# A change to a kernel

A Trainium2 kernel in raw Bass. Each change is traced through the code before it is run; then its result is given, and at the end why.

## The inputs

From the reference program:

~~~python
D_MODEL = 1024
BATCH = 1
SEQ = 512
DEPTH = 2
GRID_W = 64
CTX_LEN = 256
HEAD_DIM = 64
N_GROUPS = 4
MIX_WIDTH = D_MODEL
GROUP_WIDTH = MIX_WIDTH // N_GROUPS
GROUP_HEADS = GROUP_WIDTH // HEAD_DIM
Q_BLOCK = 128
ROPE_THETA = 10000.0
NORM_EPS = 1e-6
NEG_INF = -1e30
GQA_KV_HEADS = 2
MLA_Q_RANK = D_MODEL // 4
MLA_KV_RANK = D_MODEL // 8
MLA_NOPE_DIM = 64
MLA_ROPE_DIM = 32
MLA_V_DIM = GROUP_WIDTH // GROUP_HEADS
RWKV_DECAY_LORA = 64
RWKV_ICLR_LORA = 64
RWKV_GATE_LORA = 160
RWKV_GN_EPS = 64e-5
SWA_KV_HEADS = 2
WINDOW = 128
D_FF = 4 * D_MODEL
A_COLS = GROUP_WIDTH + 2 * GQA_KV_HEADS * HEAD_DIM
B_COLS = MLA_Q_RANK + MLA_KV_RANK + MLA_ROPE_DIM
C_COLS = 3 * GROUP_WIDTH + RWKV_DECAY_LORA + RWKV_ICLR_LORA + RWKV_GATE_LORA
D_COLS = GROUP_WIDTH + 2 * SWA_KV_HEADS * HEAD_DIM
IN_COLS = A_COLS + B_COLS + C_COLS + D_COLS
IN_CUTS = (A_COLS, A_COLS + B_COLS, A_COLS + B_COLS + C_COLS)
kernel_name = 'hybrid_parallel_group_flow_block'
~~~

The reference program's inputs, by name, type and shape:

~~~text
x: float32 [1, 512, 1024]
c: float32 [1, 1024]
ctx: float32 [1, 256, 1024]
c_ctx: float32 [1024]
w_mod: float32 [2, 1024, 6144]
b_mod: float32 [2, 6144]
g_pre_mix: float32 [2, 1024]
g_post_mix: float32 [2, 1024]
g_pre_mlp: float32 [2, 1024]
g_post_mlp: float32 [2, 1024]
w_in: float32 [2, 1024, 2496]
gqa_q_norm: float32 [2, 64]
gqa_k_norm: float32 [2, 64]
mla_q_norm: float32 [2, 256]
mla_kv_norm: float32 [2, 128]
mla_w_uq: float32 [2, 256, 384]
mla_w_ukv: float32 [2, 128, 512]
rwkv_mu: float32 [2, 1056]
rwkv_w0: float32 [2, 2, 256]
rwkv_w2: float32 [2, 2, 64, 256]
rwkv_a0: float32 [2, 2, 256]
rwkv_a2: float32 [2, 2, 64, 256]
rwkv_k_k: float32 [2, 2, 256]
rwkv_k_a: float32 [2, 2, 256]
rwkv_r_k: float32 [2, 4, 64]
rwkv_g2: float32 [2, 160, 256]
rwkv_ln_w: float32 [2, 256]
rwkv_ln_b: float32 [2, 256]
swa_sink: float32 [2, 4]
w_out: float32 [2, 1024, 1024]
w_mlp1: float32 [2, 1024, 4096]
w_mlp2: float32 [2, 4096, 1024]
~~~

## The kernel

This version passes the check below. Parts that the changes do not touch are left out, as marked.

~~~python
from contextlib import ExitStack
import concourse.bass as bass
from concourse import mybir
import numpy as np
ALU = mybir.AluOpType
ACT = mybir.ActivationFunctionType
AX = mybir.AxisListType
F32 = mybir.dt.float32
BF16 = mybir.dt.bfloat16
ds = bass.ds
P = 128
DM = 1024
KT = DM // P
LAT = 512
CTX = 256
TOK = LAT + CTX
NBL, NBC = LAT // P, CTX // P
NB = NBL + NBC
DEPTH = 2
NZ = 20
NMOD = 48
SLOTS = 4
SLAB = 1024
FFG = 4
F_IN = NMOD // SLOTS
F_OUT = F_IN + NZ // SLOTS
F_MLP = F_OUT + KT // SLOTS
FILLS = F_MLP + 2 * FFG * KT // SLOTS
# ... lines 29 to 56 left out
def backbone(nc, xT_d, cT_d, pcol_d, constf_d, constm_d, rope_d, wmask_d, wmod_d, win_d, wout_d, w1_d, w2_d,
             uq_d, ukv_d, w2a2_d, g2_d, ln_d, smask_d, out_d):
    with ExitStack() as ctx:
# ... lines 60 to 65 left out
        zT = sb("zT", NZ * TOK)
        slab = sb("slab", SLOTS * SLAB)
# ... lines 68 to 77 left out
        bon = sb("bon", NB * 4)
# ... lines 79 to 82 left out
        zv = zT[:, :].rearrange("p (k t) -> p k t", k=NZ)
# ... lines 84 to 97 left out
        vB, vA = wv(W_VB, NB, 256), wv(W_VA, NB, P)
        vD = wv(W_VD, 8, P)
        rope = wv(W_ROPE, 4, LAT)
        wmask = wv(W_WMASK, NBL, 384)
# ... lines 102 to 105 left out
        mix = hT[:, :].rearrange("p (b f) -> p b f", b=NB)
# ... lines 107 to 110 left out
        rs = zv[:, NZ - 1, :]
        uS = wv(W_U, 9, TOK)
        kd, gtok = wv(W_KD, 4, TOK), wv(W_G, NB, 256)
        lnw, lnb = wv(W_LN, 256), wv(W_LN + 256, 256)
        nkk, bh, cs = zv[:, 0:4, :], zv[:, 4:8, :], zv[:, 15:19, :]
        vtok = zT[:, 8 * TOK:10 * TOK].rearrange("p (b f) -> p b f", b=NB)
        bonus_in = zv[:, R_K:R_K + 2, :]
        yrev = zT[:, R_K * TOK:(R_K + 2) * TOK].rearrange("p (b f) -> p b f", b=NB)
# ... lines 119 to 142 left out
        s_slab = [sem(f"s_slab{q}") for q in range(SLOTS)]
        s_tile = [sem(f"s_tile{q}") for q in range(SLOTS)]
        s_silu = sem("s_silu")
        s_modps = sem("s_modps")
        s_modrow = sem("s_modrow")
        s_modT = sem("s_modT")
        s_gain = sem("s_gain")
        s_sq = sem("s_sq")
# ... lines 151 to 156 left out
        s_ev = sem("s_ev")
        s_ev2 = sem("s_ev2")
# ... lines 159 to 175 left out
        s_S = sem("s_S")
        s_nm = sem("s_nm")
        s_P = sem("s_P")
        s_es = sem("s_es")
        s_T = sem("s_T")
        s_pta = sem("s_pta")
        s_ptd = sem("s_ptd")
        s_O = sem("s_O")
        s_on = sem("s_on")
# ... lines 185 to 202 left out
        s_E, s_AR, s_BK, s_V = pair("s_E"), pair("s_AR"), pair("s_BK"), pair("s_V")
        s_pre, s_msk, s_tti, s_tok = pair("s_pre"), pair("s_msk"), pair("s_tti"), pair("s_tok")
        s_X, s_Xm, s_Tp, s_Tu = pair("s_X"), pair("s_Xm"), pair("s_Tp"), pair("s_Tu")
        s_W, s_Wt, s_kv, s_kve = pair("s_W"), pair("s_Wt"), pair("s_kv"), pair("s_kve")
        s_U, s_Us, s_dS, s_Sn, s_y, s_ye = pair("s_U"), pair("s_Us"), pair("s_dS"), pair("s_Sn"), pair("s_y"), pair("s_ye")
# ... lines 208 to 211 left out
        def streams(l):
            return ((NBL, 0), (NBC, NBL)) if l < DEPTH - 1 else ((NBL, 0),)
        SCAN = ((NBC, NBL), (NBL, 0))
# ... lines 215 to 240 left out
        def _(sp):
            sp.dma_start(cT[:, :], cT_d).then_inc(s_const, 16)
            sp.dma_start(pcol[:, :].rearrange("p (l n) -> p l n", l=DEPTH),
                         pcol_d.rearrange("l p n -> p l n")).then_inc(s_const, 16)
            sp.dma_start(kf[:, :], constf_d).then_inc(s_const, 16)
            used = [0]
# ... lines 247 to 253 stand in the diff
                used[0] += n // SLOTS
            for l in range(DEPTH):
                stream(wmod_d, l * NMOD, NMOD)
                if l == 0:
                    for k in range(KT):
                        sp.dma_start(xv[:, k, :], xT_d[:, k, :]).then_inc(s_x, 16)
                    sp.dma_start(zT[:, 0:NKM * P], constm_d).then_inc(s_maskraw, 16)
                stream(win_d, l * NZ, NZ)
                stream(wout_d, l * KT, KT)
                with sp.Fori(0, FFG) as i:
# ... lines 264 to 270 stand in the diff
                used[0] += 4 * FFG
            sp.wait_ge(s_xup, DEPTH * 2 * KT)
            sp.dma_start(out_d, xv[:, :, 0:LAT]).then_inc(s_out, 16)
            sp.wait_ge(s_out, 16)
# ... lines 275 to 280 stand in the diff
                    pool.dma_start(dst, src).then_inc(s_atab, 16)
                pool.memset(vD[:, 0, :], 0.0)
                pool.memset(vD[:, 5, :], 0.0).then_inc(s_pads, 1)
                pool.wait_ge(s_pair, 12 * l + 2)
                pool.memset(zv[:, D_V, 0:P], 0.0)
                pool.memset(zv[:, D_V, P + LAT:TOK], 0.0).then_inc(s_pads, 1)
                pool.wait_ge(s_pair, 12 * (l + 1))
# ... lines 288 to 294 stand in the diff
                                                (smask, smask_d))):
                    pool.dma_start(dst, src).then_inc(s_rtab, 16)
                zr = zv[:, R_R:NZ, :]
                for k in range(9):
                    pool.tensor_tensor(uS[:, k, 1:TOK - 1], zr[:, k, 0:TOK - 2], zr[:, k, 2:TOK], ALU.add)
                    ch.link(pool.tensor_copy(uS[:, k, 0:1], zr[:, k, 1:2]))
                    pool.tensor_copy(uS[:, k, LAT - 1:LAT], zr[:, k, LAT - 2:LAT - 1])
                    pool.tensor_copy(uS[:, k, LAT:LAT + 1], zr[:, k, LAT + 1:LAT + 2])
# ... lines 303 to 312 left out
                step0 = NB * l
                for n, b0 in SCAN:
                    with pool.Fori(0, n) as i:
                        ch.enter(i, 2)
                        for g in range(2):
                            r = G[g]
# ... lines 319 to 325 stand in the diff
                            pool.tensor_copy(r["vs"], zT[:, ds(vof + 8 * TOK, 256)]).then_inc(s_V[g], 1)
# ... lines 327 to 333 stand in the diff
                            pool.tensor_tensor(r["tt"], r["tt"], ident.unsqueeze(1).to_broadcast([P, 4, P]),
                                               ALU.add).then_inc(s_tti[g], 1)
                        ch.leave(n)
                    step0 = step0 + n
        @block.scalar
        def _(act):
            nc_ = nc.scalar
            def par(l, name, k=0):
                return pcol[:, l * NPC + PC[name] + k:l * NPC + PC[name] + k + 1]
            act.wait_ge(s_const, 48)
            nc_.activation(silu[:, :], cT[:, :], ACT.Sigmoid).then_inc(s_silu, 1)
            def squares(l, which, src):
                t = TOK if which == 0 or l < DEPTH - 1 else LAT
                if which == 1:
                    act.wait_ge(s_ev, 60 * l + 28)
                if which == 3:
                    act.wait_ge(s_ev2, 32 * (l + 1))
                if which == 2:
                    act.wait_ge(s_xup, 8 * (2 * l + 1))
                if which == 0 and l:
                    act.wait_ge(s_xup, 16 * l)
                for k in range(KT):
                    nc_.activation(sq[:, k, 0:t], src[:, k, 0:t], ACT.Square).then_inc(s_sq, 1)
            def root(n, t):
                act.wait_ge(s_ms, n + 1)
                nc_.activation(rs[:, 0:t], rs[:, 0:t], ACT.Sqrt).then_inc(s_rt, 1)
            def shifted(l, which):
                for k in range(KT):
                    act.wait_ge(s_xn, 16 * l + (8 if which == 2 else 0) + k + 1)
                    for s, a, b in segs(l, which == 2):
                        ins = nc_.activation(hv[:, k, a:b], hv[:, k, a:b], ACT.Identity,
                                             scale=gv[:, which, k, s:s + 1],
                                             bias=mv[:, (24 if which == 2 else 0) + k, s:s + 1])
# ... lines 367 to 373 stand in the diff
                squares(l, 0, xv)
                root(4 * l, TOK)
                shifted(l, 0)
# ... lines 377 to 386 stand in the diff
                    act.wait_ge(s_pss, 5 * l + n + 1)
                    nc_.activation(work[:, W_P + n * TOK:W_P + (n + 1) * TOK], ps[:, bank * 512:bank * 512 + TOK],
                                   ACT.Sqrt, scale=1.0 / width, bias=eps[:, 0:1]).then_inc(s_prt, 1)
                for n in range(12):
                    act.wait_ge(s_pair, 12 * l + n + 1)
                    o = (n % 2) * 3072
# ... lines 393 to 406 left out
                act.wait_ge(s_roped, 11 * l + 1)
                nc_.activation(kB[64:96], zv[64:96, R_MISC, :].unsqueeze(1).to_broadcast([32, 4, TOK]),
                               ACT.Copy).then_inc(s_krc, 1)
                act.wait_ge(s_roped, 11 * (l + 1))
                for n, b0 in streams(l):
                    nk = NB if b0 == 0 else NBC
# ... lines 413 to 419 stand in the diff
                        def exps(h):
                            act.wait_ge(s_nm, it * 12 + (h + 1))
                            masked = h >= 8 and b0 == 0
                            w = 640 if masked else nk * P
                            if h >= 2:
                                act.wait_ge(s_T, it * 12 + (h - 1))
                            src = prob[:, h % 2, 0:w] if masked else ps[:, (h % 2) * 1024:(h % 2) * 1024 + w]
                            nc_.activation(prob[:, h % 2, 0:w], src, ACT.Exp, bias=small[:, h:h + 1],
                                           accum_out=small[:, 16 + h:17 + h]).then_inc(s_P, 1)
# ... lines 429 to 431 left out
                        def turned(h):
# ... lines 433 to 435 left out
                            w = LAT if nk == NB else P
                            nc_.activation(probT[:, h % 2, 0:w], ps[:, 2048:2048 + w], ACT.Copy).then_inc(s_pta, 1)
# ... lines 438 to 451 left out
                for n in range(12):
                    act.wait_ge(s_rp, 12 * l + n + 1)
                    o = (n % 2) * 1024
                    if n < 2:
                        ins = nc_.activation(vtok[:, :, n * P:(n + 1) * P],
                                             ps[:, o:o + TOK].rearrange("p (b f) -> p b f", b=NB), ACT.Copy)
# ... lines 458 to 478 left out
                nc_.activation(bon[:, :], ps[:, 3584:3584 + NB * 4], ACT.Copy).then_inc(s_bon, 1)
                act.wait_ge(s_prep, 5 * l + 5)
                step0 = NB * l
                for n, b0 in SCAN:
                    with act.Fori(0, n) as i:
                        it = i + step0
# ... lines 485 to 493 stand in the diff
                                               cs[:, 2 * g + f, ds(off, P)].rearrange("p (c t) -> p c t", c=2),
                                               ACT.Exp, scale=-DECAY)
                            nc_.activation(r["ei"], cs[:, 2 * g:2 * g + 2, ds(off, P)], ACT.Exp,
                                           scale=DECAY).then_inc(s_E[g], 1)
                        for g in range(2):
                            r = G[g]
                            act.wait_ge(s_pre[g], it * 4 + 3)
                            nc_.activation(r["tok"], ps[:, g * 2048:g * 2048 + TOK].rearrange("p (a b) -> p a b", a=3),
# ... lines 502 to 508 stand in the diff
                                ins = nc_.activation(r["akv"][:, 2 * half:2 * half + 2, :],
                                                     own[:, :, 64 * half:64 * half + 64], ACT.Copy)
                            ins.then_inc(s_kve[g], 1)
                        for g in range(2):
                            r = G[g]
# ... lines 514 to 527 stand in the diff
                                if g == 0:
                                    dst = hT[64 * c:64 * c + 64, ds(bof * 1024 + 512, 256)]
                                else:
                                    dst = zT[64 * c:64 * c + 64, ds(bof * 256 + R_K * TOK, 256)]
                                for half in range(2):
                                    o = g * 2048 + (512 if half else 1024)
                                    src = ps[64 * c:64 * c + 64, o:o + 256].rearrange("p (h s i) -> p h s i", h=2, s=2)
                                    ins = nc_.activation(dst.rearrange("p (h i) -> p h i", h=4)[:, half::2, :],
                                                         src[:, :, slot, :], ACT.Copy)
                            ins.then_inc(s_ye[g], 1)
                    step0 = step0 + n
                nbk = NB if l < DEPTH - 1 else NBL
                act.wait_ge(s_rout, 2 * l + 1)
                nc_.activation(small[:, 48:48 + 4 * nbk], small[:, 48:48 + 4 * nbk], ACT.Sqrt).then_inc(s_rt, 1)
                for f in range(KT):
                    act.wait_ge(s_ot, KT * l + f + 1)
                    t = nbk * P
                    nc_.activation(oT[:, f, 0:t], ps[:, (f % 2) * 1024:(f % 2) * 1024 + t], ACT.Copy).then_inc(s_ote, 1)
# ... lines 546 to 552 stand in the diff
                root(4 * l + 1, t)
                squares(l, 2, xv)
# ... lines 555 to 563 stand in the diff
                root(4 * l + 3, t)
        @block.vector
        def _(dve):
            ch = Chain(dve, s_dve)
            V = nc.vector
            def pars(l, name, n, k=0):
# ... lines 570 to 596 left out
            for l in range(DEPTH):
# ... lines 598 to 612 left out
                dve.sem_inc(s_modT, 1)
# ... lines 614 to 635 left out
                    V.tensor_tensor(dst, x, tmp, ALU.add).then_inc(s_roped, 1)
                dve.wait_ge(s_paire, 12 * (l + 1))
                for n, b0 in streams(l):
                    nk = NB if b0 == 0 else NBC
                    win = b0 == 0
                    with dve.Fori(0, n) as i:
# ... lines 642 to 648 stand in the diff
                                dve.wait_ge(s_T, it * 12 + (h - 1))
                                V.tensor_tensor(prob[:, h % 2, 0:384], ps[:, o:o + 384],
                                                work[:, ds(i * 384 + W_WMASK, 384)], ALU.add)
                                ch.link(V.tensor_copy(prob[:, h % 2, 384:640], ps[:, o + 512:o + TOK]))
                                src = prob[:, h % 2, 0:640]
                            nm = small[:, h:h + 1]
# ... lines 655 to 660 left out
                        def turned(h):
                            dve.wait_ge(s_T, it * 12 + (h + 1))
                            if h >= 2:
                                dve.wait_ge(s_O, it * 12 + (h - 1))
                            a = LAT if win else P
                            n_ = P if h >= 8 or not win else CTX
# ... lines 667 to 673 stand in the diff
                            ch.link(V.reciprocal(sm, sm))
                            dve.wait_ge(s_O, it * 12 + (h + 1))
                            grp, hh = h // 4, h % 4
                            col = (0, 256, 768)[grp] + hh * 64
                            half = (hh % 2) if grp == 1 else hh // 2
                            o = 3072 + (h % 2) * 512 + half * 64
                            V.tensor_scalar(hT[:, ds(i * 1024 + (b0 * 1024 + col), 64)], ps[:, o:o + 64], sm, None,
                                            ALU.mult).then_inc(s_on, 1)
# ... lines 682 to 726 left out
                dve.sem_inc(s_prep, 1)
                step0 = NB * l
                for n, b0 in SCAN:
                    with dve.Fori(0, n) as i:
                        it = i + step0
                        ch.enter(i, 2 * (1 + 2))
                        for g in range(2):
                            r = G[g]
# ... lines 735 to 741 stand in the diff
                                                          src.rearrange("p (c t) -> p c t", c=2),
                                                          r["ep"][:, f, :, lo[j]:lo[j] + 64], ALU.mult)
                            ins.then_inc(s_AR[g], 1)
                        for g in range(2):
                            r = G[g]
                            m2 = mask(g, 0, 2).unsqueeze(1).to_broadcast([P, 4, 256])
# ... lines 748 to 781 left out
                        for k in range(2):
                            for g in range(2):
# ... lines 784 to 789 left out
                                V.tensor_tensor(r["u"][rows].rearrange("p (b j) i -> p b (j i)", b=2),
                                                banks2(g * 2048, P)[rows],
                                                r["uv"][rows].rearrange("p (b c) -> p b c", b=2),
                                                ALU.add).then_inc(s_Us[g], 1)
                            for g in range(2):
                                r = G[g]
                                c = k if g == 0 else 1 - k
                                end = 64 if g == 0 else 0
                                dve.wait_ge(s_dS[g], it * 2 + (k + 1))
# ... lines 799 to 805 stand in the diff
                        ch.leave(n)
# ... lines 807 to 813 stand in the diff
                v4 = vt.rearrange("p b (h i) -> p b h i", h=4)
                tmp = wv(W_SCR, NB, 256)[:, 0:nbk, :]
                t4 = tmp.rearrange("p b (h i) -> p b h i", h=4)
                mean = small[:, 72:72 + 4 * nbk]
                var = small[:, 48:48 + 4 * nbk]
# ... lines 819 to 839 left out
                post(l, 1)
                pre(l, 2)
                t = TOK if l < DEPTH - 1 else LAT
                for k in range(KT):
                    ins = V.memset(yT[:, k, 0:t], 0.0)
# ... lines 845 to 858 stand in the diff
            def mm(out, lhsT, rhs, start=True, stop=True):
                return pe.matmul(out, lhsT, rhs, start=start, stop=stop)
            fills = [0]
            def product(rhs, o, q, i, t):
                pe.wait_ge(s_slab[q], i * 16 + 16 * (fills[0] + 1))
# ... lines 864 to 878 left out
            pe.wait_ge(s_silu, 2)
            pe.wait_ge(s_const, 48)
            for l in range(DEPTH):
                t = TOK if l < DEPTH - 1 else LAT
                nbk = t // P
# ... lines 884 to 890 stand in the diff
                            k = 2 * q + j
                            ins = mm(ps[0:2, 3584:4096], silu[:, 2 * k:2 * k + 2],
# ... lines 893 to 899 stand in the diff
                pe.wait_ge(s_modT, l + 1)
                ssq(l, 0)
                pe.wait_ge(s_h, 16 * l + 8)
                with pe.Fori(0, NZ // SLOTS) as i:
# ... lines 904 to 912 stand in the diff
                for n, (first, cnt, mat, bank) in enumerate(((0, 1, bd, 0), (1, 1, bd, 2), (2, 1, bd, 4), (3, 2, ones, 6),
# ... lines 914 to 920 stand in the diff
                        for j in range(cnt):
                            ins = mm(ps[:, bank * 512 + a:bank * 512 + b], mat,
                                     work[:, (first + j) * TOK + a:(first + j) * TOK + b], j == 0, j == cnt - 1)
                    ins.then_inc(s_pss, 1)
                pe.wait_ge(s_prt, 5 * (l + 1))
                def turn(n, tile):
                    o = (n % 2) * 3072
                    for b in range(NB):
# ... lines 929 to 972 left out
                pe.wait_ge(s_pads, 2 * (l + 1))
                for n, b0 in streams(l):
                    win = b0 == 0
                    nk = NB if win else NBC
                    with pe.Fori(0, n) as i:
# ... lines 978 to 986 stand in the diff
                                q, k, rows = qb[0:96, hh, :], kB[:, hh, :], slice(0, 96)
                            else:
                                rows = slice(64 * (hh // 2), 64 * (hh // 2) + 64)
                                q = (qa, None, qd)[grp][rows, hh % 2, :]
                                k = zv[:, (A_K, None, D_K)[grp], :]
                            if win and grp == 2:
                                if hh == 0:
                                    pe.wait_ge(s_kw, i + (NBL * l + 1))
                                mm(ps[:, o:o + 384], q, kwin[rows, :])
                            elif win:
                                mm(ps[:, o:o + LAT], q, k[rows, 0:LAT])
# ... lines 998 to 1016 stand in the diff
                            if grp == 2 and win:
                                kb = [0, 1, 2, NBL, NBL + 1]
                            for j, b in enumerate(kb):
                                if grp == 0:
                                    v = vA[:, b, :]
                                elif grp == 1:
                                    v = vB[:, b, (hh // 2) * P:(hh // 2) * P + P]
                                elif win and j < 3:
                                    v = work[:, ds(i * P + (W_VD + j * P), P)]
                                else:
                                    v = vD[:, b + 2, :]
# ... lines 1028 to 1034 stand in the diff
                            turns(h)
# ... lines 1036 to 1042 stand in the diff
                for n in range(12):
                    if n >= 2:
                        pe.wait_ge(s_rpe, 12 * l + n - 1)
                    o = (n % 2) * 1024
                    if n < 2:
                        for b in range(NB):
# ... lines 1049 to 1069 left out
                for b in range(NB):
# ... lines 1071 to 1073 left out
                ins.then_inc(s_bonps, 1)
                pe.wait_ge(s_bon, l + 1)
                pe.wait_ge(s_prep, 5 * l + 5)
                step0 = NB * l
                for n, b0 in SCAN:
                    with pe.Fori(0, n) as i:
# ... lines 1080 to 1089 stand in the diff
                            ins.then_inc(s_pre[g], 1)
                            for s, h, f, rows in HEADS:
                                ins = mm(ps[:, o + 1024 + 256 * s:o + 1280 + 256 * s], r["kt"][rows, f, :],
                                         r["ar"][rows, f, :, :].rearrange("p j t -> p (j t)"))
                            ins.then_inc(s_pre[g], 1)
                        for g in range(2):
# ... lines 1096 to 1131 left out
                        for g in range(2):
# ... lines 1133 to 1137 left out
                            ins.then_inc(s_kv[g], 1)
                        for g in range(2):
# ... lines 1140 to 1148 left out
                                ins = mm(ps[:, o + P * s:o + P * (s + 1)], r["tt"][:, s, :],
                                         r["akv"][:, 2 * b:2 * b + 2, :].rearrange("p h i -> p (h i)"))
                            ins.then_inc(s_kv[g], 1)
                        for k in range(2):
                            for g in range(2):
                                r, o = G[g], g * 2048
# ... lines 1155 to 1162 stand in the diff
                                ins.then_inc(s_U[g], 1)
                            for g in range(2):
# ... lines 1165 to 1172 stand in the diff
                                    ins = mm(out, r["tok"][tr, 1, 64 * h:64 * h + 64], r["u"][tr, s, :], False, True)
                                ins.then_inc(s_dS[g], 1)
                        for g in range(2):
                            r, o = G[g], g * 2048
                            for s, h, f, rows in HEADS:
                                c = o + (512 if h % 2 else 1024) + P * f
                                out = ps[:, c:c + P]
                                two = [P, 2, 64]
                                mm(out, r["ar"][rows, f, 1, :], st[g][rows, f, :, :].rearrange("p s i -> p (s i)"), True, False)
                                mm(out, r["abr"][:, s, P:256], r["u"][:, s, :].unsqueeze(1).to_broadcast(two), False, False)
                                ins = mm(out, r["akr"][:, s, P:256],
                                         r["vs"][:, 64 * h:64 * h + 64].unsqueeze(1).to_broadcast(two), False, True)
                            ins.then_inc(s_y[g], 1)
# ... lines 1186 to 1192 stand in the diff
                    for b in range(nbk):
                        ins = pe.transpose(ps[:, (f % 2) * 1024 + b * P:(f % 2) * 1024 + (b + 1) * P],
                                           mix[:, b, f * P:(f + 1) * P], ident)
                    ins.then_inc(s_ot, 1)
# ... lines 1197 to 1203 stand in the diff
                ssq(l, 2)
                pe.wait_ge(s_h, 16 * (l + 1))
# ... lines 1206 to 1212 stand in the diff
                                ins = mm(ps[:, (k % 2) * 1024 + a:(k % 2) * 1024 + b],
                                         slab[:, q * SLAB + j * P:q * SLAB + (j + 1) * P], hv[:, j, a:b], j == 0, j == KT - 1)
                        ins.then_inc(s_tile[q], 1)
                    pe.wait_ge(s_h1, i * KT + (32 * l + KT))
# ... lines 1217 to 1225 stand in the diff
                                ins = mm(ps[:, 2048 + (k % 2) * 1024 + a:2048 + (k % 2) * 1024 + b],
                                         slab[:, q * SLAB + j * P:q * SLAB + (j + 1) * P], h1[:, j, a:b], j == 0, j == KT - 1)
                        ins.then_inc(s_tile[q], 1)
                fills[0] += 4 * FFG
                ssq(l, 3)
def constants():
# ... lines 1232 to 1239 left out
    def rotation(dim, base, size, matrix, cos, sin):
        n = dim // 4
        for part in range(2):
            ang = place[part][None, :] * inv[dim][:, None]
            for half in range(2):
                at = base + part * 2 * n + half * n
                other = base + part * 2 * n + (1 - half) * n
                cos[at:at + n] = np.cos(ang)
                sin[at:at + n] = np.sin(ang)
                for j in range(n):
                    matrix[other + j, at + j] = -1.0 if half == 0 else 1.0
# ... lines 1251 to 1258 left out
    for g in range(2):
        before = (lambda a, b: a < b) if g == 0 else (lambda a, b: a > b)
        km.append(same & before(row, col))
        km.append(same & (before(row, col) | (row == col)))
        first = (row // 2 == col // 2) & before(col, row)
        km += [first, first.T]
# ... lines 1265 to 1267 left out
    wmask = np.full((NBL, P, 384), NEG, np.float32)
    key = np.arange(384)[None, :] - P
    for b in range(NBL):
# ... lines 1271 to 1276 left out
def kernel(**inputs):
# ... lines 1278 to 1294 left out
    mod = a["w_mod"].reshape(L, SLOTS, 2, P, 12, 512).transpose(0, 4, 1, 3, 2, 5).reshape(L * NMOD, P, 1024)
# ... lines 1296 to 1327 left out
~~~

## The check

Each version is built for the chip and then run in the instruction-level simulator with its race detector on. The run must end, and the outputs must be finite and agree with the reference within bounds. A version can fail by a data race, a semaphore race, a deadlock, NaN or inf, wrong values, a read of memory that it has not written, or a refusal by the build. The simulator fills memory that was never written with NaN and refuses most reads of bytes that still belong to an earlier tile. The race detector takes semaphore waits and drains, with what follows from them, as order. Queue order serves between TensorE's matmuls and transposes, except in the row-tile case below; on another engine it does not order a compute instruction's write after an earlier compute instruction's read, whatever the distance. It also counts as data races, when nothing orders them, two engines on one PSUM bank and 32-partition quadrant, reads included; two matmuls from different row tiles of one tiling mode into one bank and quadrant; and two Pool instructions in which different Q7 cores both read or both write the same 16 partitions, the cores being counted from each operand's start partition. A wait on an engine's compute instruction covers its earlier compute instructions. Most reads of SBUF or PSUM bytes last written under another tensor's name are refused, padding included.

## Change 1, to the kernel above

~~~diff
--- before.py
+++ after.py
@@ -247,7 +247,7 @@
             def stream(src, first, n):
                 with sp.Fori(0, n // SLOTS) as i:
                     for q in range(SLOTS):
-                        sp.wait_ge(s_tile[q], used[0] + i)
+                        sp.wait_ge(s_tile[q], 1 + used[0] + i)
                         sp.dma_start(slab[:, q * SLAB:(q + 1) * SLAB],
                                      src[ds(first + i * SLOTS + q, 1), :, :].rearrange("a p n -> (a p) n")
                                      ).then_inc(s_slab[q], 16)
@@ -264,7 +264,7 @@
                     for half, src in ((0, w1_d), (1, w2_d)):
                         for k in range(KT):
                             q = k % SLOTS
-                            sp.wait_ge(s_tile[q], i * 4 + (used[0] + 2 * half + k // SLOTS))
+                            sp.wait_ge(s_tile[q], 1 + i * 4 + (used[0] + 2 * half + k // SLOTS))
                             sp.dma_start(slab[:, q * SLAB:(q + 1) * SLAB],
                                          src[ds(i * KT + (l * FFG * KT + k), 1), :, :].rearrange("a p n -> (a p) n")
                                          ).then_inc(s_slab[q], 16)
@@ -275,6 +275,9 @@
         @block.gpsimd
         def _(pool):
             ch = Chain(pool, s_pool)
+            for first in (s_S, s_ev, s_ev2, s_modrow, s_P, s_pta, s_ptd, s_on, *s_tile, *s_y, *s_kv, *s_Sn, *s_AR, *s_BK,
+                          *s_ye, *s_Us):
+                pool.sem_inc(first, 1)
             for l in range(DEPTH):
                 pool.wait_ge(s_modT, l + 1)
                 for dst, src in ((rope, rope_d), (wmask, wmask_d), (uq, uq_d[l]), (ukv, ukv_d[l])):
@@ -288,7 +291,7 @@
                 pool.wait_ge(s_roped, 11 * l + 7)
                 pool.wait_ge(s_pads, 2 * (l + 1))
                 with pool.Fori(0, NBL) as i:
-                    pool.wait_ge(s_S, (l * NB + i) * 12)
+                    pool.wait_ge(s_S, 1 + (l * NB + i) * 12)
                     pool.tensor_copy(kwin, zv[:, D_V, ds(i * P, 384)]).then_inc(s_kw, 1)
                 pool.wait_ge(s_on, 12 * (l * NB + (NB if l == 0 else NBL)))
                 for i, (dst, src) in enumerate(((w2a2, w2a2_d[l]), (g2a, g2_d[l, :, 0:256]), (g2b, g2_d[l, 0:32, 256:512]),
@@ -319,7 +322,7 @@
                             off = i * P + b0 * P if g == 0 else i * (-P) + (b0 + n - 1) * P
                             vof = i * 256 + b0 * 256 if g == 0 else i * (-256) + (b0 + n - 1) * 256
                             pool.wait_ge(s_E[g], i + (step0 + 1))
-                            pool.wait_ge(s_y[g], i + step0)
+                            pool.wait_ge(s_y[g], 1 + i + step0)
                             pool.tensor_tensor(r["bt"], bh[:, 2 * g:2 * g + 2, ds(off, P)], r["ei"], ALU.mult)
                             pool.tensor_tensor(r["kt"], kd[:, 2 * g:2 * g + 2, ds(off, P)], r["ei"],
                                                ALU.mult).then_inc(s_BK[g], 1)
@@ -327,7 +330,7 @@
                         for g in range(2):
                             r = G[g]
                             pool.wait_ge(s_msk[g], (i + step0) * 3 + 1)
-                            pool.wait_ge(s_kv[g], (i + step0) * 2)
+                            pool.wait_ge(s_kv[g], 1 + (i + step0) * 2)
                             ch.link(pool.tensor_tensor(
                                 r["tt"], r["abr"][:, :, 0:P],
                                 mask(g, 3).unsqueeze(1).to_broadcast([P, 4, P]), ALU.mult))
@@ -367,7 +370,7 @@
                     ins.then_inc(s_h, 1)
             for l in range(DEPTH):
                 with act.Fori(0, 12) as i:
-                    act.wait_ge(s_tile[3], i + (FILLS * l + 1))
+                    act.wait_ge(s_tile[3], 1 + i + (FILLS * l + 1))
                     nc_.activation(work[0:2, ds(i * 512, 512)], ps[0:2, 3584:4096], ACT.Copy).then_inc(s_modrow, 1)
                 if l == 0:
                     act.wait_ge(s_x, 16 * KT)
@@ -377,10 +380,10 @@
                 act.wait_ge(s_masks, 1)
                 with act.Fori(0, NZ // SLOTS) as i:
                     for q in range(SLOTS):
-                        act.wait_ge(s_tile[q], i + (FILLS * l + F_IN + 1))
+                        act.wait_ge(s_tile[q], 1 + i + (FILLS * l + F_IN + 1))
                         nc_.activation(zT[:, ds(i * (SLOTS * TOK) + q * TOK, TOK)],
                                        ps[:, (q % 2) * 1024:(q % 2) * 1024 + TOK], ACT.Copy).then_inc(s_ev, 1)
-                act.wait_ge(s_ev, 60 * l + NZ)
+                act.wait_ge(s_ev, 1 + 60 * l + NZ)
                 for n, tile in enumerate((A_Q, A_Q + 1, A_K, C_Q, C_Q + 1, C_KV)):
                     nc_.activation(work[:, n * TOK:(n + 1) * TOK], zv[:, tile, :], ACT.Square).then_inc(s_psq, 1)
                 for n, (width, bank) in enumerate(((64, 0), (64, 2), (64, 4), (256, 6), (128, 0))):
@@ -413,7 +416,7 @@
                     with act.Fori(0, n) as i:
                         it = i + (l * NB + b0)
                         off = i * P + b0 * P
-                        act.wait_ge(s_S, it * 12)
+                        act.wait_ge(s_S, 1 + it * 12)
                         nc_.activation(qa, zv[:, A_Q:A_Q + 2, ds(off, P)], ACT.Copy, scale=0.125)
                         nc_.activation(qd, zv[:, D_Q:D_Q + 2, ds(off, P)], ACT.Copy, scale=0.125)
                         nc_.activation(qb[0:96], qB[0:96, :, ds(off, P)], ACT.Copy, scale=96.0 ** -0.5).then_inc(s_qt, 1)
@@ -485,9 +488,9 @@
                         for g in range(2):
                             r = G[g]
                             off = i * P + b0 * P if g == 0 else i * (-P) + (b0 + n - 1) * P
-                            act.wait_ge(s_Sn[g], it * 2)
-                            act.wait_ge(s_AR[g], it)
-                            act.wait_ge(s_BK[g], it)
+                            act.wait_ge(s_Sn[g], 1 + it * 2)
+                            act.wait_ge(s_AR[g], 1 + it)
+                            act.wait_ge(s_BK[g], 1 + it)
                             lo = 1 if g == 0 else 0
                             for f in range(2):
                                 nc_.activation(r["ep"][:, f, :, lo:lo + 64],
@@ -502,7 +505,7 @@
                                            ACT.Copy).then_inc(s_tok[g], 1)
                         for g in range(2):
                             r = G[g]
-                            act.wait_ge(s_kv[g], it * 2 + 1)
+                            act.wait_ge(s_kv[g], 1 + it * 2 + 1)
                             o = g * 2048 + 1536
                             for half in range(2):
                                 own = ps[:, o + 256 * half:o + 256 * half + 256].rearrange("p (s c) -> p s c", s=2)
@@ -514,14 +517,14 @@
                             act.wait_ge(s_W[g], it + 1)
                             nc_.activation(r["wt"], ps[:, g * 2048 + 1024:g * 2048 + 1280].rearrange("p (f t) -> p f t", f=2),
                                            ACT.Copy).then_inc(s_Wt[g], 1)
-                            act.wait_ge(s_kv[g], it * 2 + 2)
+                            act.wait_ge(s_kv[g], 1 + it * 2 + 2)
                             o = g * 2048
                             for j in range(2):
                                 own = ps[:, o:o + 512].rearrange("p (f c) -> p f c", f=2)[:, :, j * 192:j * 192 + 64]
                                 ins = nc_.activation(r["uv"].rearrange("p (h c) -> p h c", h=4)[:, j::2, :], own, ACT.Copy)
                             ins.then_inc(s_kve[g], 1)
                         for g in range(2):
-                            act.wait_ge(s_y[g], it + 1)
+                            act.wait_ge(s_y[g], 1 + it + 1)
                             bof = i + b0 if g == 0 else i * (-1) + (b0 + n - 1)
                             for c in range(2):
                                 slot = c if g == 0 else 1 - c
@@ -546,7 +549,7 @@
                 t = TOK if l < DEPTH - 1 else LAT
                 with act.Fori(0, KT // SLOTS) as i:
                     for q in range(SLOTS):
-                        act.wait_ge(s_tile[q], i + (FILLS * l + F_OUT + 1))
+                        act.wait_ge(s_tile[q], 1 + i + (FILLS * l + F_OUT + 1))
                         nc_.activation(zT[:, ds(i * (SLOTS * TOK) + q * TOK, t)],
                                        ps[:, (q % 2) * 1024:(q % 2) * 1024 + t], ACT.Copy).then_inc(s_ev, 1)
                 squares(l, 1, yT)
@@ -555,9 +558,9 @@
                 root(4 * l + 2, t)
                 shifted(l, 2)
                 with act.Fori(0, FFG) as i:
-                    act.wait_ge(s_tile[3], i * 4 + (FILLS * l + F_MLP))
+                    act.wait_ge(s_tile[3], 1 + i * 4 + (FILLS * l + F_MLP))
                     for k in range(KT):
-                        act.wait_ge(s_tile[k % SLOTS], i * 4 + (FILLS * l + F_MLP + k // SLOTS + 1))
+                        act.wait_ge(s_tile[k % SLOTS], 1 + i * 4 + (FILLS * l + F_MLP + k // SLOTS + 1))
                         nc_.activation(h1[:, k, 0:t], ps[:, (k % 2) * 1024:(k % 2) * 1024 + t],
                                        ACT.Relu).then_inc(s_ev, 1)
                 squares(l, 3, yT)
@@ -642,7 +645,7 @@
                         it = i + (l * NB + b0)
                         ch.enter(i, (8 if win else 4) + 12 + 4)
                         def peak(h):
-                            dve.wait_ge(s_S, it * 12 + (h + 1))
+                            dve.wait_ge(s_S, 1 + it * 12 + (h + 1))
                             o = (h % 2) * 1024
                             src = ps[:, o:o + nk * P]
                             if h >= 8 and win:
@@ -667,7 +670,7 @@
                             V.tensor_copy(probT[:, h % 2, a:a + n_], ps[:, 2560:2560 + n_]).then_inc(s_ptd, 1)
                         def normed(h):
                             sm = small[:, 16 + h:17 + h]
-                            dve.wait_ge(s_P, it * 12 + (h + 1))
+                            dve.wait_ge(s_P, 1 + it * 12 + (h + 1))
                             if h >= 8:
                                 dve.wait_ge(s_es, it * 4 + (h - 7))
                                 ch.link(V.tensor_tensor(sm, sm, small[:, 32 + h:33 + h], ALU.add))
@@ -735,7 +738,7 @@
                             off = i * P + b0 * P if g == 0 else i * (-P) + (b0 + n - 1) * P
                             lo = (0, 1) if g == 0 else (1, 0)
                             dve.wait_ge(s_E[g], it + 1)
-                            dve.wait_ge(s_y[g], it)
+                            dve.wait_ge(s_y[g], 1 + it)
                             for f in range(2):
                                 for j, src in enumerate((nkk[:, 2 * g + f, ds(off, P)], zv[:, R_R + f, ds(off, P)])):
                                     ins = V.tensor_tensor(r["ar"][:, f, j, :].rearrange("p (c t) -> p c t", c=2),
@@ -799,7 +802,7 @@
                                 ch.link(V.tensor_tensor(s1[g], st[g][:, :, k, :], ps[:, g * 2048 + 1536:g * 2048 + 1664]
                                                         .rearrange("p (f i) -> p f i", f=2), ALU.add))
                                 if k == 1:
-                                    dve.wait_ge(s_y[g], it + 1)
+                                    dve.wait_ge(s_y[g], 1 + it + 1)
                                 V.tensor_tensor(st[g][:, :, 1 - k, :], s1[g],
                                                 r["ep"][:, :, c, end:end + 1].to_broadcast([P, 2, 64]),
                                                 ALU.mult).then_inc(s_Sn[g], 1)
@@ -807,7 +810,7 @@
                     step0 = step0 + n
                 nbk = NB if l < DEPTH - 1 else NBL
                 for g in range(2):
-                    dve.wait_ge(s_ye[g], NB * (l + 1))
+                    dve.wait_ge(s_ye[g], 1 + NB * (l + 1))
                 y = yrev[:, 0:nbk, :]
                 y4 = yrev[:, 0:nbk, :].rearrange("p b (h i) -> p b h i", h=4)
                 vt = vtok[:, 0:nbk, :]
@@ -845,14 +848,14 @@
                 ch.link(ins)
                 with dve.Fori(0, FFG) as i:
                     for k in range(KT):
-                        dve.wait_ge(s_ev, i * KT + (60 * l + NZ + KT + k + 1))
+                        dve.wait_ge(s_ev, 1 + i * KT + (60 * l + NZ + KT + k + 1))
                         V.tensor_tensor(h1[:, k, 0:t], h1[:, k, 0:t], h1[:, k, 0:t], ALU.mult).then_inc(s_h1, 1)
-                    dve.wait_ge(s_ev2, i * KT + 32 * l)
+                    dve.wait_ge(s_ev2, 1 + i * KT + 32 * l)
                     for k in range(KT):
-                        dve.wait_ge(s_tile[k % SLOTS], i * 4 + (FILLS * l + F_MLP + 2 + k // SLOTS + 1))
+                        dve.wait_ge(s_tile[k % SLOTS], 1 + i * 4 + (FILLS * l + F_MLP + 2 + k // SLOTS + 1))
                         o = 2048 + (k % 2) * 1024
                         V.tensor_tensor(yT[:, k, 0:t], yT[:, k, 0:t], ps[:, o:o + t], ALU.add).then_inc(s_ev2, 1)
-                dve.wait_ge(s_ev2, 32 * (l + 1))
+                dve.wait_ge(s_ev2, 1 + 32 * (l + 1))
                 post(l, 3)
         @block.tensor
         def _(pe):
@@ -884,7 +887,7 @@
                 if l:
                     pe.wait_ge(s_ms, 4 * l)
                 with pe.Fori(0, 12) as i:
-                    pe.wait_ge(s_modrow, i + 12 * l)
+                    pe.wait_ge(s_modrow, 1 + i + 12 * l)
                     for q in range(SLOTS):
                         pe.wait_ge(s_slab[q], i * 16 + 16 * (fills[0] + 1))
                         for j in range(2):
@@ -893,7 +896,7 @@
                                      slab[:, q * SLAB + j * 512:q * SLAB + (j + 1) * 512], k == 0, k == KT - 1)
                         ins.then_inc(s_tile[q], 1)
                 fills[0] += 12
-                pe.wait_ge(s_modrow, 12 * (l + 1))
+                pe.wait_ge(s_modrow, 1 + 12 * (l + 1))
                 for m in range(NMOD):
                     ins = pe.transpose(ps[:, 3584 + 2 * m:3586 + 2 * m], work[0:2, m * P:(m + 1) * P], ident[0:2, 0:2])
                 ins.then_inc(s_modps, 1)
@@ -904,9 +907,9 @@
                     for q in range(SLOTS):
                         tile = i * SLOTS + (60 * l + q)
                         if l or q >= 2:
-                            pe.wait_ge(s_ev, tile - 1)
+                            pe.wait_ge(s_ev, 1 + tile - 1)
                         else:
-                            pe.wait_ge(s_ev, i * SLOTS)
+                            pe.wait_ge(s_ev, 1 + i * SLOTS)
                         ins = product(hv, (q % 2) * 1024, q, i, TOK)
                         ins.then_inc(s_tile[q], 1)
                 fills[0] += NZ // SLOTS
@@ -914,7 +917,7 @@
                                                              (5, 1, ones, 0))):
                     pe.wait_ge(s_psq, 6 * l + first + cnt)
                     if n == 0:
-                        pe.wait_ge(s_ev, 60 * l + NZ)
+                        pe.wait_ge(s_ev, 1 + 60 * l + NZ)
                     if n == 4:
                         pe.wait_ge(s_prt, 5 * l + 1)
                     for a, b in ((0, LAT), (LAT, TOK)):
@@ -978,9 +981,9 @@
                         it = i + (l * NB + b0)
                         def scores(h):
                             if h >= 2:
-                                pe.wait_ge(s_P, it * 12 + (h - 1))
+                                pe.wait_ge(s_P, 1 + it * 12 + (h - 1))
                             else:
-                                pe.wait_ge(s_P, it * 12)
+                                pe.wait_ge(s_P, 1 + it * 12)
                             grp, hh = h // 4, h % 4
                             o = (h % 2) * 1024
                             if grp == 1:
@@ -998,19 +1001,19 @@
                             oc = o + LAT if win else o
                             mm(ps[:, oc:oc + CTX], q, k[rows, LAT:TOK]).then_inc(s_S, 1)
                         def turns(h):
-                            pe.wait_ge(s_P, it * 12 + (h + 1))
-                            pe.wait_ge(s_pta, it * 12 + h)
-                            pe.wait_ge(s_ptd, it * 12 + h)
+                            pe.wait_ge(s_P, 1 + it * 12 + (h + 1))
+                            pe.wait_ge(s_pta, 1 + it * 12 + h)
+                            pe.wait_ge(s_ptd, 1 + it * 12 + h)
                             for b in range(5 if win and h >= 8 else nk):
                                 c = 2048 + b * (P if win else 512)
                                 ins = pe.transpose(ps[:, c:c + P],
                                                    prob[:, h % 2, b * P:(b + 1) * P], ident)
                             ins.then_inc(s_T, 1)
                         def output(h):
-                            pe.wait_ge(s_pta, it * 12 + (h + 1))
-                            pe.wait_ge(s_ptd, it * 12 + (h + 1))
+                            pe.wait_ge(s_pta, 1 + it * 12 + (h + 1))
+                            pe.wait_ge(s_ptd, 1 + it * 12 + (h + 1))
                             if h >= 2:
-                                pe.wait_ge(s_on, it * 12 + (h - 1))
+                                pe.wait_ge(s_on, 1 + it * 12 + (h - 1))
                             grp, hh = h // 4, h % 4
                             o = 3072 + (h % 2) * 512
                             kb = list(range(NB)) if win else list(range(NBL, NB))
@@ -1028,7 +1031,7 @@
                                 ins = mm(ps[:, o:o + P], probT[:, h % 2, j * P:(j + 1) * P], v, j == 0, j == len(kb) - 1)
                             ins.then_inc(s_O, 1)
                         pe.wait_ge(s_qt, it + 1)
-                        pe.wait_ge(s_on, it * 12)
+                        pe.wait_ge(s_on, 1 + it * 12)
                         scores(0)
                         scores(1)
                         for h in range(12):
@@ -1036,7 +1039,7 @@
                             if h < 10:
                                 scores(h + 2)
                             output(h)
-                pe.wait_ge(s_on, 12 * (l * NB + (NB if l == 0 else NBL)))
+                pe.wait_ge(s_on, 1 + (12 * (l * NB + (NB if l == 0 else NBL))))
                 pe.wait_ge(s_shift, 9 * (l + 1))
                 pe.wait_ge(s_gate, 2 * l + 1)
                 pe.wait_ge(s_rtab, 64 * (l + 1))
@@ -1080,10 +1083,10 @@
                         it = i + step0
                         for g in range(2):
                             r, o = G[g], g * 2048
-                            pe.wait_ge(s_AR[g], it + 1)
-                            pe.wait_ge(s_BK[g], it + 1)
-                            pe.wait_ge(s_ye[g], it)
-                            pe.wait_ge(s_Sn[g], it * 2)
+                            pe.wait_ge(s_AR[g], 1 + it + 1)
+                            pe.wait_ge(s_BK[g], 1 + it + 1)
+                            pe.wait_ge(s_ye[g], 1 + it)
+                            pe.wait_ge(s_Sn[g], 1 + it * 2)
                             for s, h, f, rows in HEADS:
                                 ins = mm(ps[:, o + 256 * s:o + 256 * s + 256], r["bt"][rows, f, :],
                                          r["ar"][rows, f, :, :].rearrange("p j t -> p (j t)"))
@@ -1155,8 +1158,8 @@
                                 if k == 0:
                                     pe.wait_ge(s_Wt[g], it + 1)
                                     pe.wait_ge(s_kve[g], it * 2 + 2)
-                                pe.wait_ge(s_Sn[g], it * 2 + k)
-                                pe.wait_ge(s_Us[g], it * 2 + k)
+                                pe.wait_ge(s_Sn[g], 1 + it * 2 + k)
+                                pe.wait_ge(s_Us[g], 1 + it * 2 + k)
                                 for s, h, f, rows in HEADS:
                                     c = o + 512 * (s // 2) + 64 * (s % 2)
                                     ins = mm(ps[:, c:c + 64], r["wt"][rows, f, :], st[g][rows, f, k, :])
@@ -1165,8 +1168,8 @@
                                 r, o = G[g], g * 2048
                                 c = k if g == 0 else 1 - k
                                 tr = slice(64 * c, 64 * c + 64)
-                                pe.wait_ge(s_Us[g], it * 2 + (k + 1))
                                 pe.wait_ge(s_const, 48)
+                                pe.wait_ge(s_Us[g], 1 + it * 2 + (k + 1))
                                 for s, h, f, rows in HEADS:
                                     out = ps[rows, o + 1536 + 64 * f:o + 1600 + 64 * f]
                                     mm(out, r["tok"][tr, 2, 64 * h:64 * h + 64], r["vs"][tr, 64 * h:64 * h + 64], True, False)
@@ -1186,7 +1189,7 @@
                     step0 = step0 + n
                 pe.wait_ge(s_rout, 2 * (l + 1))
                 for g in range(2):
-                    pe.wait_ge(s_Sn[g], 2 * NB * (l + 1))
+                    pe.wait_ge(s_Sn[g], 1 + 2 * NB * (l + 1))
                 for f in range(KT):
                     if f >= 2:
                         pe.wait_ge(s_ote, KT * l + f - 1)
@@ -1197,7 +1200,7 @@
                 pe.wait_ge(s_ote, KT * (l + 1))
                 with pe.Fori(0, KT // SLOTS) as i:
                     for q in range(SLOTS):
-                        pe.wait_ge(s_ev, i * SLOTS + (60 * l + NZ + q - 1))
+                        pe.wait_ge(s_ev, 1 + i * SLOTS + (60 * l + NZ + q - 1))
                         product(oT, (q % 2) * 1024, q, i, t).then_inc(s_tile[q], 1)
                 fills[0] += KT // SLOTS
                 ssq(l, 1)
@@ -1206,7 +1209,7 @@
                 with pe.Fori(0, FFG) as i:
                     for k in range(KT):
                         q = k % SLOTS
-                        pe.wait_ge(s_ev, i * KT + (60 * l + NZ + KT + k - 1))
+                        pe.wait_ge(s_ev, 1 + i * KT + (60 * l + NZ + KT + k - 1))
                         pe.wait_ge(s_slab[q], i * 64 + 16 * (fills[0] + k // SLOTS + 1))
                         for a, b in ((0, LAT), (LAT, TOK)) if t == TOK else ((0, LAT),):
                             for j in range(KT):
@@ -1217,9 +1220,9 @@
                     for k in range(KT):
                         q = k % SLOTS
                         if k >= 2:
-                            pe.wait_ge(s_ev2, i * KT + (32 * l + k - 1))
+                            pe.wait_ge(s_ev2, 1 + i * KT + (32 * l + k - 1))
                         else:
-                            pe.wait_ge(s_ev2, i * KT + 32 * l)
+                            pe.wait_ge(s_ev2, 1 + i * KT + 32 * l)
                         pe.wait_ge(s_slab[q], i * 64 + 16 * (fills[0] + 2 + k // SLOTS + 1))
                         for a, b in ((0, LAT), (LAT, TOK)) if t == TOK else ((0, LAT),):
                             for j in range(KT):
~~~

### Trace

1. The diff, hunk by hunk.
- SP `stream` and the MLP weight loop: waits on `s_tile[q]` raised by 1.
- Pool start: new `pool.sem_inc(first, 1)` on `s_S, s_ev, s_ev2, s_modrow, s_P, s_pta, s_ptd, s_on`, the four `s_tile`, and the pairs `s_y, s_kv, s_Sn, s_AR, s_BK, s_ye, s_Us`: 8 + 4 + 14 = 26 increments.
- Pool: waits on `s_S`, `s_y[g]`, `s_kv[g]` raised. The wait on `s_on` in the same hunk is unchanged.
- ACT: waits on `s_tile`, one on `s_ev`, and on `s_S`, `s_Sn`, `s_AR`, `s_BK`, `s_kv`, `s_y` raised.
- DVE: waits on `s_S`, `s_P`, `s_y`, `s_ye`, `s_ev`, `s_ev2`, `s_tile` raised.
- PE: waits on `s_modrow`, `s_ev`, `s_P`, `s_pta`, `s_ptd`, `s_on`, `s_AR`, `s_BK`, `s_ye`, `s_Sn`, `s_Us`, `s_ev2` raised; one `s_Us` wait now stands after `pe.wait_ge(s_const, 48)`.
- No buffer, bank, shape or operand changes.

2. The seeding. A seeded semaphore reads 1 more than before, so a raised wait keeps its meaning only if the seed comes before every real increment, and an unraised wait on a seeded semaphore asks for one event fewer. The 26 increments are Pool's first instructions, with no wait in front, so they cannot block. The new operands are semaphores only and need no memory check.

3. `s_tile[q]`, start. SP's first wait is `1 + used[0] + i` = 1, met only by the seed, since no slab is filled before it. The DMA raises `s_slab[q]` to 16, PE waits for 16, and only then does `ins.then_inc(s_tile[q], 1)` fire. The seed therefore precedes PE's first increment for each q. Trip 1 waits for 2, trip 11 for 12: seed plus i matmul groups, as intended. ACT's `1 + i + (FILLS * l + 1)` is 2 at l = 0, i = 0: seed plus the first group. FILLS = 12 + 5 + 2 + 16 = 35, matching `used` growing 12 + 5 + 2 + 16 per layer. These counts agree.

4. `s_modrow`. PE waits `1 + i + 12 * l` = 1 on trip 0; ACT's first increment follows `s_tile[3]` = 2, which follows PE's trip 0. The seed is first. After the loop PE waits 13 = seed + 12 copies. Consistent.

5. The other seeds. Is any first real increment unordered with its seed? `s_ev`: PE waits `1 + i * SLOTS` = 1 before the first product, and ACT's copy follows that product. `s_S`: ACT waits 1 before `s_qt`, which PE waits on. `s_P`, `s_pta`, `s_ptd`, `s_on`, `s_y`, `s_Sn`, `s_AR`, `s_BK`, `s_ye`, `s_Us`: each has a raised wait of value 1 at it = 0 upstream of its producer (`scores(0)`, `turns(0)`, `pe.wait_ge(s_on, 1 + it * 12)`, the scan heads). `s_kv` and `s_ev2` have the waits `1 + (i + step0) * 2` on Pool and `1 + i * KT + 32 * l` on DVE, the latter ahead of DVE's own increments. The seed order holds where printed.

6. Printed waits on seeded semaphores that were left unraised. There are three:
- `act.wait_ge(s_ev, 60 * l + 28)` in `squares`, which == 1.
- `act.wait_ge(s_ev2, 32 * (l + 1))` in `squares`, which == 3.
- `pool.wait_ge(s_on, 12 * (l * NB + (NB if l == 0 else NBL)))`.
In execution order the Pool wait comes first (after attention), then `s_ev`, then `s_ev2`.

7. The Pool wait on `s_on`, l = 0. The value is 72. DVE raises `s_on` once per `normed(h)`: 6 blocks × 12 = 72, so the final count is now 73, and 72 is met at `normed(10)` of it = 5. What did the 72nd increment cover? It follows `dve.wait_ge(s_O, it * 12 + 12)`, so it covered `output(11)`, whose matmuls read `probT[:, 1, ...]` and `vD[:, b + 2, :]`. `normed(10)` covers `output(10)`, `turns(10)` and the exp of head 10. `scores(11)` stands before `output(9)` in PE's queue and is covered; `turns(11)`, `output(11)` and both `turned(11)` copies are not. Pool then issues DMAs into `w2a2`, `g2a`, `g2b`, `smask` and writes `uS`, a view of `work`, as are `vD`, `vB`, `rope`, `wmask`. The offsets `W_U`, `W_VD` and those of `prob` and `probT` are left out, so the overlap cannot be shown; this is a possible race. The wait itself is met by one definite DVE increment, with the seed ordered long before, so it is not ambiguous.

8. The `s_ev` wait, l = 0. Real increments per layer: 20 copies of the input product, 8 of the output product, 32 Relu, total 60, agreeing with the constant. After the output loop the count is 1 + 20 + 8 = 29. The wait asks 28, met when the 7th copy completes (i = 1, q = 2). The 8th copy, i = 1, q = 3, writes `zT[:, ds(1 * 3072 + 3 * 768, 768)]`, tile 7 of `zT`, columns 5376 to 6143. Next comes `squares(l, 1, yT)`, which for k = 0..7 reads `src[:, k, 0:t]`. The definition of `yT` is left out; the wait for exactly 20 + 8 directly after that loop marks it as the evacuated product, eight tiles wide.

9. Is the read at k = 7 ordered after the 8th copy by anything else? Both are on ACT. Between them lie the weakened wait and seven Square instructions; `squares` waits on nothing else when which == 1. The check takes only waits and drains, with what follows from them, as order on ACT. The Trainium skill, "VectorE: DVE Perf Modes", reports a stale same-engine read measured for a ScalarE output and says the compiler treats such a read as needing a semaphore. No printed line covers the 8th copy, and this holds on every schedule.

10. The `s_ev2` wait, l = 0. DVE raises it 4 × 8 = 32 times; with the seed the end count is 33, and DVE's own wait was raised to 33. ACT waits 32, met by the add for i = 3, k = 6. The last add, `V.tensor_tensor(yT[:, k, 0:t], yT[:, k, 0:t], ps[:, o:o + t], ALU.add)` with k = 7, writes `yT[:, 7, 0:768]`, and `squares(l, 3, yT)` reads the same bytes under the same name. ACT's last earlier wait, on `s_tile[3]` for the Relu of i = 3, precedes that add. A DVE write and an ACT read of the same SBUF bytes have no order, and every line of this pair is printed.

11. Remaining places. PE's `1 + tile - 1` at l = 0, q = 2, i = 0 is 2: seed plus the copy that frees columns 0 to 767, as before. The swap with `s_const` changes nothing, that semaphore having reached 48 at the start. Can a raised wait hang? Every raised semaphore is in the seed list, and the last values, such as `s_Sn` = 1 + 24 and `s_ev2` = 1 + 64, are reached. Left-out lines in `turned`, the X/T stage and the DVE scan may hold more waits on seeded semaphores; they are not counted.

12. Weighing. The seeds are ordered and no hang appears. Three waits now ask for one event fewer. First in time is step 7, a possible race resting on unseen offsets; next step 9, near certain; last step 10, certain from printed lines alone. All three are unordered memory accesses that the race detector should report before any output is compared. The forecast is a data race in layer 0.

Verdict before the run: it fails with a data race (chance of passing: 2 in 100).

### Result

The version failed with a data race.

~~~text
RaceCondition: Single-core race (core 0)
READ(zT) without proper synchronization with prior op WRITE(zT) which is Activation instruction #477, but this READ is only synchronized with Activation instructions through #476.
Prior Instruction I-1920 : ACT Activation out=[dt.float32@zT_set:R[Activation_tmp_1918][[15360, 128], [1, 768]]] in=[dt.float32@ps_set+1024:[[4096, 128], [1, 768]], 0, 1, 0] func=ActivationFunctionType.Copy  update:S[s_ev]++1
Current Instruction I-1931 : ACT Activation out=[dt.float32@zT_set+11520:[[15360, 128], [1, 768]]] in=[dt.float32@zT_set+5376:[[15360, 128], [1, 768]], 0, 1, 0] func=ActivationFunctionType.Square  update:S[s_sq]++1
~~~

## Trying a fix

Step 9 found it: READ at `zT_set+5376` is the Square of k = 7, 5376 = 7 × 768; #477, I-1920, is the eighth copy, and the wait for 28 reaches only #476. The seed needs 29; steps 7 and 10 name the same slip, mended too.

~~~diff
--- before.py
+++ after.py
@@ -294,5 +294,5 @@
                     pool.wait_ge(s_S, 1 + (l * NB + i) * 12)
                     pool.tensor_copy(kwin, zv[:, D_V, ds(i * P, 384)]).then_inc(s_kw, 1)
-                pool.wait_ge(s_on, 12 * (l * NB + (NB if l == 0 else NBL)))
+                pool.wait_ge(s_on, 1 + 12 * (l * NB + (NB if l == 0 else NBL)))
                 for i, (dst, src) in enumerate(((w2a2, w2a2_d[l]), (g2a, g2_d[l, :, 0:256]), (g2b, g2_d[l, 0:32, 256:512]),
                                                 (smask, smask_d))):
@@ -349,7 +349,7 @@
                 t = TOK if which == 0 or l < DEPTH - 1 else LAT
                 if which == 1:
-                    act.wait_ge(s_ev, 60 * l + 28)
+                    act.wait_ge(s_ev, 1 + 60 * l + 28)
                 if which == 3:
-                    act.wait_ge(s_ev2, 32 * (l + 1))
+                    act.wait_ge(s_ev2, 1 + 32 * (l + 1))
                 if which == 2:
                     act.wait_ge(s_xup, 8 * (2 * l + 1))
~~~

The waits now ask for 29, 33 and 73 at layer 0, the seed plus every real increment, so the last copy, add and normalised head are covered. At layer 1 they ask for 89, 65 and 121, all reached, so no hang follows. The changes add no instruction or memory. The remaining risk is a seeded semaphore waited on in a left-out line, still one short, which this first race could have hidden. A pass is likely. Chance of passing: 88 in 100.

The patched version passed the check.

The pass confirms the cure: the wait again covers the eighth copy, on simulation alone, since the patched version was not run on a chip. It gives up nothing of the change and adds no order beyond the original's and the seed's. The `s_ev2` and `s_on` hunks were not tested alone. For `s_ev`, the forecast's "the seed plus every real increment" is false: 29 counts the seed and 28 of layer 0's 60. No other printed wait needs mending.

## Why change 1 failed

The rule is the check's: only waits and drains, with what follows from them, order a read after an earlier write on ACT. Before the change nothing seeded `s_ev`, so 28 meant all the copies of both products.

Harm on a chip is unsettled: the Trainium skill, "VectorE: DVE Perf Modes", measures stale same-engine reads between consecutive instructions and says one intervening DVE op removes them; seven Squares intervene here.

The trace in hindsight. Steps 8 and 9 decided it, and their count and column hold. Step 2's "only if the seed comes before every real increment" is too strict: a raised wait also keeps its meaning where each real increment that it does not count comes after the wait, or after the increments that it counts, the seed among them. Step 8 rested on the left-out definition of `yT`; the message confirms that the Square reads tile 7 of `zT`. Step 7 rested on left-out offsets, and its list of what `normed(10)` leaves uncovered also rests on the left-out call order on ACT and DVE; no race was reported there before this one, so that overlap stays unshown, though the patched version raises that wait too; step 12's "All three are unordered memory accesses" is therefore unsupported for that one. Step 10's fault on `s_ev2` lies later and was not reached; the patched version does not have it. Step 11's doubt about left-out waits is settled for the check: the patched version changes only printed waits and passes.

To carry over. When a change seeds semaphores with an extra increment, list every wait on each seeded name, including those in helpers such as `squares` that the diff does not touch. For each unraised wait, find the last instruction it no longer covers, and who then reads or overwrites the bytes that it wrote, or overwrites those that it read, on the same engine too.
